# A change to a kernel

A Trainium2 kernel in raw Bass. Each change is traced through the code before it is run; then its result is given, and at the end why.

## The inputs

From the reference program:

~~~python
D_MODEL = 2048
BATCH = 1
SEQ = 256
DEPTH = 1
N_BRANCH = 4
BRANCH_WIDTH = D_MODEL // 4
LRU_WIDTH = BRANCH_WIDTH
LRU_BLOCKS = 8
LRU_BLOCK_DIM = LRU_WIDTH // LRU_BLOCKS
LRU_CONV = 4
LRU_C = 8.0
POOL_WIDTH = BRANCH_WIDTH
POOL_WINDOWS = (2, 4, 8, 16)
POOL_GROUPS = 4
POOL_GROUP_DIM = POOL_WIDTH // POOL_GROUPS
SCONV_WIDTH = BRANCH_WIDTH
SCONV_K = 3
ATTN_HEADS = 8
HEAD_DIM = BRANCH_WIDTH // ATTN_HEADS
ATTN_WIDTH = ATTN_HEADS * HEAD_DIM
Q_BLOCK = 128
D_FF = 4 * D_MODEL
EPS = 1e-6
IN_SIZES = (LRU_WIDTH, POOL_WIDTH, 3 * SCONV_WIDTH, 3 * ATTN_WIDTH, ATTN_HEADS, N_BRANCH * D_MODEL)
N_IN = sum(IN_SIZES)
HEAD_DIM_2 = 64
A_HEADS = 8
A_WIDTH = A_HEADS * HEAD_DIM_2
DILATED_PAIRS = ((128, 1), (512, 4), (2048, 16))
B_WIDTH = 512
CONV_WIDTH = 31
C_Q_HEADS = 16
C_KV_HEADS = 2
C_WIDTH = C_Q_HEADS * HEAD_DIM_2
C_WINDOW = 128
MIX_WIDTH = A_WIDTH + B_WIDTH + C_WIDTH
IN_WIDTH = sum(IN_WIDTHS)
D_FF_2 = -(-(8 * D_MODEL) // (3 * 256)) * 256
BLOCK = 128
def setup_inputs(seed=0):
    out = dict(first_inputs(seed))
    for name, value in second_inputs(seed + 1).items():
        if name != "x":
            out[name + "_2"] = value
    return out
def setup_inputs(seed=0):
    import zlib
    import numpy as np
    out = dict(_drawn_inputs(seed))
    spreads = {}
    factors = {'lru_br': 8.0,
     'lru_bi': 8.0,
     'q_norm_g': 4.522,
     'k_norm_g': 4.631,
     'norm1_g_2': 8.0,
     'a_q_g_2': 8.0,
     'a_k_g_2': 8.0,
     'conv_b_2': 26.001,
     'conv_ln_g_2': 45.395,
     'conv_ln_b_2': 43.936,
     'c_q_g_2': 8.0,
     'c_k_g_2': 8.0,
     'c_sinks_2': 129.716,
     'norm2_g_2': 6.291}
    for name, (base, spread) in spreads.items():
        noise = np.random.default_rng([zlib.crc32(name.encode()), seed]).standard_normal(out[name].shape)
        drawn = base * np.exp(spread * noise) if base else spread * noise
        out[name] = __import__('jax').numpy.asarray(drawn.astype(out[name].dtype))
    for name, factor in factors.items():
        out[name] = (out[name] * factor).astype(out[name].dtype)
    return out
~~~

## The kernel

This version passes the check below. Parts that the changes do not touch are left out, as marked.

~~~python
from contextlib import ExitStack
import numpy as np
import concourse.bass as bass
from concourse import mybir
F32 = mybir.dt.float32
F32R = mybir.dt.float32r
I32 = mybir.dt.int32
ALU = mybir.AluOpType
ACT = mybir.ActivationFunctionType
AX = mybir.AxisListType
P = 128
T = 256
MT = T // P
D = 2048
KT = D // P
NW = 512
UK = 4
# ... lines 18 to 21 left out
W = 512
CT = W // P
NB = 4
HEADS = 8
HD = 64
# ... lines 27 to 31 left out
LRU_TAPS, SC_TAPS, CONV_TAPS = 4, 3, 31
LP, PP, SP_, CP = LRU_TAPS - 1, 15, SC_TAPS - 1, CONV_TAPS - 1
# ... lines 34 to 36 left out
HEAD1 = [IN_XA, IN_POOL, IN_GC, IN_XC, IN_GB, IN_Q, IN_K, IN_V]
I2_AQ, I2_AK, I2_AV, I2_BU, I2_BG, I2_CQ0, I2_CQ1, I2_CKV = 0, 512, 1024, 1536, 2048, 2560, 3072, 3584
# ... lines 39 to 45 stand in the diff
    "AAADAAAA"
    + ("AAAA" + "DDDD") * 4
    + "DDDD"
    + "AAAA" + ("DDDD" + "AAAA") * 3 + "DDDD"
# ... lines 50 to 58 left out
def readers_before(run, who):
    return READERS[:run].count(who)
# ... lines 61 to 63 left out
def build(nc, t, out):
    ctx = ExitStack()
    with ctx:
        sem = lambda name: ctx.enter_context(nc.semaphore(name))
        base = -(-nc.sbuf_base // 32) * 32
        room = (nc.sbuf_usable_end - base) // KB - 1
        ctx.enter_context(nc.sbuf_tensor("arena", [P, room * 256], F32))
        def at(name, kb, shape, dtype=F32):
            return nc.alloc_sbuf_tensor_at(name, shape, dtype, offset=base + int(kb * KB))
# ... lines 73 to 84 left out
        c0 = 172
        ident = at("ident", c0, [P, P])
        tri = at("tri", c0 + 0.5, [P, P])
        ones = at("ones", c0 + 1, [P, P])
        mask = at("mask", c0 + 1.5, [P, T])
        par = at("par", c0 + 2.5, [P, CT, NPAR])
        bcast = at("bcast", c0 + 3.25, [P, NBC])
        f_raw = at("f_raw", c0 + 5, [P, KT, HEADS])
        steps = at("steps", c0 + 8, [P, 16], I32)
        f_hi = at("f_hi", c0 + 5.5, [P, KT, HEADS], F32R)
        f_lo = at("f_lo", c0 + 6, [P, KT, HEADS], F32R)
        smalls = at("smalls", c0 + 6.5, [P, 384])
        f_heads = at("f_heads", c0 + 8.25 + 21, [P, T])
        c1 = c0 + 8.25
# ... lines 99 to 111 left out
        rows_par = at("rows_par", 156, [P, W])
# ... lines 113 to 132 left out
        c2 = c1 + 39.5
        assert c2 <= room, (c2, room)
        qT = at("qT", c1, [P, HEADS, T])
        kT = at("kT", c1 + 8, [P, HEADS, T])
        scores = at("scores", c1 + 16, [P, NW])
        probs = at("probs", c1 + 18, [P, 2, NW])
        probsT = at("probsT", c1 + 22, [P, NW])
        acc = ctx.enter_context(nc.psum_tensor("acc", [P, 2, MT, NW], F32))
        tp = ctx.enter_context(nc.psum_tensor("tp", [P, 2, NW], F32))
# ... lines 142 to 149 stand in the diff
        silT = at("silT", c1, [P, CT, T])
        q_tok = at("q_tok", c1 + 12.5, [P, 2, MT, W])
        q2T = at("q2T", c1 + 20.5, [P, 2, CT, T])
        kv_tok = at("kv_tok", c1 + 28.5, [P, MT, 2 * P])
        k_dup = at("k_dup", c1 + 30.5, [P, MT, 2, 2, HD])
        kwT = at("kwT", c1 + 32.5, [P, 2, T])
        win_mask = at("win_mask", c1 + 34.5, [P, T])
        dil_mask = at("dil_mask", c1 + 35.5, [P, T])
        mult4 = at("mult4", c1 + 36.5, [P, P])
# ... lines 159 to 164 left out
        k_tok = at("k_tok", 156, [P, MT, W])
        kdT = at("kdT", 160, [P, CT, T])
        vd_sb = at("vd_sb", 164, [P, MT, W])
        squares2 = at("squares2", 168, [P, MT, W])
# ... lines 169 to 183 left out
        read_act = sem("read_act")
# ... lines 185 to 195 left out
        dve_own, pool_own = sem("dve_own"), sem("pool_own")
        consts, pads = sem("consts"), sem("pads")
        rc_ready = sem("rc_ready")
        rows_in, bc_in, f_in, sw_in = sem("rows_in"), sem("bc_in"), sem("f_in"), sem("sw_in")
        par_turned, par_ready = sem("par_turned"), sem("par_ready")
# ... lines 201 to 220 left out
        tp_free = [sem(f"tp_free{b}") for b in range(2)]
        h2_sq, h2_sum, h2_root, h2_scaled, h2_gained = [
# ... lines 223 to 229 stand in the diff
        sink_arg, sink_exp = sem("sink_arg"), sem("sink_exp")
        pads2, silu_done = sem("pads2"), sem("silu_done")
        merged_ready = sem("merged_ready")
        class Chain:
            def __init__(self, eng, s):
                self.eng, self.s, self.n = eng, s, 0
            def mark(self, ins):
                ins.then_inc(self.s, 1)
                self.n += 1
                return self.n
            def need(self, n):
                self.eng.wait_ge(self.s, n)
            def done(self, ins):
                self.need(self.mark(ins))
# ... lines 244 to 253 left out
        def load_unit(eng, group, j, w, kt, col, cols=NW):
            if not (isinstance(group, int) and group == 0):
                eng.wait_ge(lo_split, group * (UN * HV) + (j - RAW + 1) * HV)
            src = w[:, kt:kt + UK, col:col + cols] if isinstance(col, int) else w[:, kt:kt + UK, bass.ds(col, cols)]
            eng.dma_start(raw[:, j, :, 0:cols], src).then_inc(landed[j], 16)
        halves = [slice(h * (UK // HV), (h + 1) * (UK // HV)) for h in range(HV)]
        def hi_unit(eng, group, j, cols=NW):
# ... lines 261 to 263 left out
            for half in range(HV):
                k = halves[half]
                eng.activation(whi[:, j % SPL, k, 0:cols], raw[:, j, k, 0:cols], ACT.Copy).then_inc(hi_split, 1)
# ... lines 267 to 287 left out
        def pair_free(eng, run, i=0, runs_a=0, runs_d=0):
# ... lines 289 to 293 left out
            eng.wait_ge(read_act if who == "A" else read_dve, count * MT + (i * (step * MT) if step else 0))
        def turn(eng, src, before):
            for m in range(MT):
                if not (isinstance(before, int) and before == 0):
                    eng.wait_ge(op_lo, before + m - 1)
# ... lines 299 to 301 left out
        def turned_hi(eng, before, hi, kt):
            for m in range(MT):
                eng.wait_ge(turned, before + m + 1)
                eng.activation(hi[:, kt:kt + CT, m * P:(m + 1) * P],
                               tp[:, m].rearrange("p (c t) -> p c t", c=CT), ACT.Copy).then_inc(op_hi, 1)
        def turned_lo(eng, before, hi, lo, kt):
            for m in range(MT):
                eng.wait_ge(op_hi, before + m + 1)
                eng.tensor_tensor(lo[:, kt:kt + CT, m * P:(m + 1) * P],
                                  tp[:, m].rearrange("p (c t) -> p c t", c=CT),
# ... lines 312 to 317 left out
        R_HEAD2, R_OUT2, R_PAIR0, R_DOWN0, R_LOOP2 = 76, 84, 96, 102, 106
        T_XN4, T_HID2 = 66, 74
# ... lines 320 to 331 stand in the diff
        def tp_use(name):
            b = int(name in TP1)
            return b, (TP0, TP1)[b].index(name)
# ... lines 335 to 346 left out
        attentions = [Attention(
            0, lambda h: qT[0:AUG, h, :], lambda h: kT[0:AUG, h, :], lambda h, kt: v_sb[:, kt, h * HD:(h + 1) * HD],
            lambda tile: tp[:, tile], (scores, probs, probsT), (negmax, rowsum, rinv), mask)]
        def windowed(a):
            return Attention(
                a, lambda h: pair_of(q2T[:, a - 1], h), lambda h: kwT[(h % 2) * HD:(h % 2 + 1) * HD, a - 1, :],
                lambda h, kt: kv_tok[:, kt, P + (a - 1) * HD:P + a * HD], lambda tile: tp[:, 0],
                (scores2, probs2, probsT2), [x[:, a - 1] for x in (negmax2, rowsum2, rinv2)], win_mask,
                (nsink[:, (a - 1) * HEADS:a * HEADS], sink_e[:, a - 1]))
        attentions += [windowed(1), windowed(2), Attention(
            3, lambda h: pair_of(q2T[:, 0], h), lambda h: pair_of(kdT, h),
            lambda h, kt: vd_sb[:, kt, h * HD:(h + 1) * HD], lambda tile: tp[:, 0],
            (scores2, probs2, probsT2), [x[:, 2] for x in (negmax2, rowsum2, rinv2)], dil_mask)]
        def same(x, width):
            return lambda m: [x[:, m, 0:width].rearrange("p (h d) -> p h d", d=HD)]
        NORMS2 = [(run, src, gain, same(src, W), W) for run, src, gain in (
            (HEAD2.index(I2_CQ0), q_tok[:, 0], B_CQG), (HEAD2.index(I2_CQ1), q_tok[:, 1], B_CQG),
# ... lines 364 to 370 stand in the diff
        MID_TURNS2 = {29: ("q30", 3, q_tok[:, 0], 0), 30: ("q31", 3, q_tok[:, 0], 1)}
        TURNED2 = {15: q2T[:, 0], 16: q2T[:, 0], 24: q2T[:, 1], 25: q2T[:, 1], 29: q2T[:, 0], 30: q2T[:, 0],
# ... lines 373 to 382 left out
        def chunk(n, width=NW):
            return slice(n * width, (n + 1) * width) if isinstance(n, int) else bass.ds(n * width, width)
        def head_view(x):
            return x.rearrange("p (a b d) -> p b a d", b=2, d=HD)
        @block.sync
        def _(sp):
            def rows_load():
                for r, name in ((R_CONV, "lru_conv_w"), (R_SC, "sconv_w"), (R_CONV2, "conv_w_2")):
                    w = t[name][0]
                    sp.dma_start(rows_par[r:r + w.shape[0], :], w).then_inc(rows_in, 16)
                for r, name in ((R_CONVB, "lru_conv_b"), (R_BR, "lru_br"), (R_BI, "lru_bi"), (R_LAM, "lru_lambda"),
# ... lines 394 to 403 stand in the diff
                sp.wait_ge(pads, 2)
                for dst, name in ((wr_sb, "lru_wr"), (wi_sb, "lru_wi")):
                    for b in range(2):
                        sp.dma_start(dst[b * HD:(b + 1) * HD, :, b * HD:(b + 1) * HD],
                                     t[name][0, b::2].rearrange("h i j -> i h j")).then_inc(sw_in, 16)
                sp.dma_start(pw_sb[:, :, :], t["pool_w"][0].rearrange("g i j -> i g j")).then_inc(sw_in, 16)
            for j in range(UN):
                sp.dma_start(gainB[:, chunk(j)], t["norm_mix_g"][0, chunk(j)].partition_broadcast(P)).then_inc(x_in[j], 16)
                sp.dma_start(xres[:, :, chunk(j)],
# ... lines 413 to 476 left out
        def _(pool):
# ... lines 478 to 502 left out
            for g in range(CT):
                src, dst, width = xpT[:, g, :], pool_a, 1
                while width < 2 << g:
                    lo = 2 * width - 1
                    own.done(pool.tensor_tensor(dst[:, lo:], src[:, lo:], src[:, lo - width:PP + T - width], ALU.add))
                    src, dst, width = dst[:, :], (pool_b if dst is pool_a else pool_a), 2 * width
# ... lines 509 to 530 left out
            def merge(n):
                for k in range(1, NB):
                    run = R_GATE0 + n * 2 * NB + NB + k
                    pool.wait_ge(read_dve, readers_before(run + 1, "D") * MT)
                    if k > 1:
                        pool.wait_ge(merged_ready, n * (NB - 1) + k - 1)
                    pool.tensor_tensor(xres[:, :, chunk(n)], xres[:, :, chunk(n)], stage[:, :, :],
                                       ALU.add).then_inc(merged_ready, 1)
            for n in range(UN):
                merge(n)
            def gained(run, n, gain=gainB):
                pool.wait_ge(read_dve, readers_before(run + 1, "D") * MT)
# ... lines 543 to 545 left out
            def squares(run, i=0):
                for m in range(MT):
                    pool.wait_ge(read_act, i * (UN * MT) + readers_before(run, "A") * MT + m + 1)
# ... lines 549 to 560 left out
            pool.memset(hT[:, :, 0:CP], 0.0).then_inc(pads2, 1)
# ... lines 562 to 574 left out
                               pattern=[[1, P]], channel_multiplier=-1).then_inc(masks_ready, 1)
            pool.affine_select(out=far[:, :], in_=far[:, :], compare_op=ALU.is_ge, fill=0.0, base=-1,
# ... lines 577 to 591 stand in the diff
                    for o in dst(m):
# ... lines 593 to 629 stand in the diff
                    pool.wait_ge(turned, T_XN4 + n * MT)
                gained(R_OUT2 + 2 * UN + n, n, gain2)
        @block.scalar
        def _(act):
            def evac(run, out, func=ACT.Copy, done=None, cols=NW):
                act.wait_ge(units_used, UN * (run + 1) if done is None else done)
                for m in range(MT):
                    act.activation(out(m), acc[:, run % 2, m, 0:cols], func, scale=rstd[:, m:m + 1]).then_inc(read_act, 1)
            def relu_evac(run, done):
                evac(run, lambda m: stage[:, m, :], ACT.Relu, done)
            def side_copy(n, out):
                act.wait_ge(side_turned, n + 1)
                rows = out.shape[0]
                act.activation(out, tp[0:rows, n % 2].rearrange("p (c t) -> p c t", c=CT), ACT.Copy).then_inc(side_read, 1)
# ... lines 644 to 646 left out
            def norm_squares(norm, n):
                act.wait_ge(x_in[n], 32)
                if norm or n:
                    act.wait_ge(sq_done, (norm * UN + n) * MT)
# ... lines 651 to 653 left out
            def norm_root(norm):
                act.wait_ge(msq_done, norm + 1)
# ... lines 656 to 659 left out
            def exps(a, g):
                tile, heads = GROUPS[g]
                width = (tile + 1) * P
# ... lines 663 to 693 left out
            def side(s):
# ... lines 695 to 749 left out
                if s == 26:
                    head_root_of(0)
                    act.wait_ge(pool_mm, 1)
                    for c in range(CT):
                        act.activation(opB_hi[:, CT + c, :], sd[:, c // 2, (c % 2) * T:(c % 2 + 1) * T], ACT.Copy,
                                       scale=par[:, c, R_PSCALE:R_PSCALE + 1]).then_inc(y_hi, 1)
# ... lines 756 to 817 left out
            for c in range(UN):
                for j in range(UN):
                    hi_unit(act, G_UP0 + c, j)
                    if j == 0 and c == 0:
                        act.wait_ge(read_dve, readers_before(R_UP0, "D") * MT)
# ... lines 823 to 835 left out
            with act.Fori(0, 3) as i:
                for r in range(2 * UN):
                    g = i * 8 + (G_DLOOP + r)
                    for j in range(UN):
# ... lines 840 to 843 left out
                        if up >= 0 and j == 2:
                            before = T_HID + (up if r == 0 else UN + up) * MT
                            turned_hi(act, i * (UN * MT) + before, opA_hi, up * CT)
            for n in range(UN):
                for j in range(UN):
# ... lines 849 to 853 left out
                    if n and j == 0:
                        act.wait_ge(read_dve, readers_before(R_DLAST + n, "D") * MT)
                        norm_squares(2, n - 1)
                    if n and j == 2:
# ... lines 858 to 867 stand in the diff
                kt = MIX_KT[a]
                act.activation(opA_hi[:, kt:kt + CT, m * P:(m + 1) * P], tp[:, b].rearrange("p (c t) -> p c t", c=CT),
                               ACT.Copy).then_inc(mix_hi, 1)
            EVAC2 = [lambda m: u_sb[:, m, :], lambda m: sig_sb[:, m, :], lambda m: q_tok[:, 0, m, :],
                     lambda m: kv_tok[:, m, :], lambda m: q_tok[:, 1, m, :], lambda m: q_tok[:, 0, m, :],
                     lambda m: k_tok[:, m, :], lambda m: vd_sb[:, m, :]]
            def side2(s):
                if s == 0:
                    act.wait_ge(read_dve, readers_before(R_HEAD2, "D") * MT)
# ... lines 877 to 879 left out
                    turned_hi(act, T_XN3 + 3 * MT, opB_hi, 3 * CT)
                if s == 10:
# ... lines 882 to 889 stand in the diff
                    tp_copy("y0", y_tok[:, 0, :].rearrange("p (c t) -> p c t", c=CT))
                    tp_copy("y1", y_tok[:, 1, :].rearrange("p (c t) -> p c t", c=CT))
# ... lines 892 to 899 stand in the diff
                    for c in range(CT):
                        act.activation(silT[:, c, :], silT[:, c, :], ACT.Silu, bias=par[:, c, R_LNB:R_LNB + 1],
                                       scale=par[:, c, R_LNG:R_LNG + 1]).then_inc(silu_done, 1)
                    act.wait_ge(silu_done, CT)
                if s == 31:
                    act.activation(opA_hi[:, K_CONV:K_CONV + CT, :], silT[:, :, :], ACT.Copy).then_inc(conf_hi, 1)
# ... lines 906 to 908 left out
                if s in (14, 18, 22, 26, 30):
                    n = (s - 14) // 4
                    act.wait_ge(h2_sum, n + 1)
                    act.activation(hroot[:, :], hsum[:, :], ACT.Sqrt).then_inc(h2_root, 1)
                if s == 27:
                    act.wait_ge(ln_var, 1)
# ... lines 915 to 929 stand in the diff
                for a in attentions[1:]:
                    attention_side(a, s)
                if s % UN == 0 and 0 < s <= 8 * UN:
                    r = s // UN - 1
                    if r == 0:
                        act.wait_ge(rstd_done, 3)
# ... lines 936 to 941 stand in the diff
                    turned_hi(act, T_XN4 + (s - 47) * MT, opB_hi, (s - 47) * CT)
                if 46 <= s <= 49:
                    n = s - 46
                    act.wait_ge(read_dve, readers_before(R_OUT2 + 2 * UN + n + 1, "D") * MT)
# ... lines 946 to 948 left out
            for u in range(12 * UN):
                hi_unit(act, G_HEAD2 + u // UN, u % UN, head2_cols(HEAD2[u // UN]) if u < 8 * UN else NW)
                side2(u)
            def gate_evac(run, done, i=0):
                act.wait_ge(read_dve, i * (2 * CH2_LOOP * MT) + readers_before(run, "D") * MT)
# ... lines 954 to 969 left out
            with act.Fori(0, 2) as i:
                for r in range(LOOP2_RUNS):
                    for j in range(UN):
# ... lines 973 to 976 left out
                        if r % 2 == 0 and 1 <= c <= CH2_LOOP and j == 2:
                            before = T_HID2 + (CH2_FIRST + c - 1) * MT
                            turned_hi(act, i * (CH2_LOOP * MT) + before, opA_hi, (c - 1) * CT)
        @block.tensor
        def _(pe):
# ... lines 982 to 1008 left out
            def qk(a, g):
                tile, heads = GROUPS[g]
                width = (tile + 1) * P
# ... lines 1012 to 1038 left out
                    pv(a, s - 4)
            def attention_mid(a, s):
                if 3 <= s - A0[a.set] < 3 + len(GROUPS):
# ... lines 1042 to 1048 stand in the diff
                    tr.then_inc(par_turned, 1)
                if s == 3:
                    pe.wait_ge(f_split, 2)
# ... lines 1052 to 1057 left out
                if s == 4:
# ... lines 1059 to 1063 left out
                    pe.wait_ge(read_act, 2)
                    stage_turn(0)
                if s == 8:
                    pe.wait_ge(read_act, 4)
# ... lines 1068 to 1085 left out
                if s == 20:
                    pe.wait_ge(read_act, 8)
# ... lines 1088 to 1191 left out
            def tp_turn(name, blocks):
                b, n = tp_use(name)
                if n:
                    pe.wait_ge(tp_free[b], n)
                for c, x in enumerate(blocks):
                    tr = pe.transpose(tp[:, b, c * P:(c + 1) * P], x, ident[:, :])
                tr.then_inc(tp_full[b], 1)
            def tp_read(name):
                b, n = tp_use(name)
                pe.wait_ge(tp_free[b], n + 1)
            def quarters(x):
                return [x[:, c * P:(c + 1) * P] for c in range(CT)]
            def mix_turn(name, a, m):
# ... lines 1205 to 1211 stand in the diff
                return lambda tile: tp_read(names[tile])
            def pv_wait(a):
                def wait(g):
                    tile = GROUPS[g][0]
                    pe.wait_ge(tp_free[0], tp_use(f"o{a.set}{tile}")[1])
                    if a.set == 3:
                        pe.wait_ge(read_act, readers_before(R_HEAD2 + len(HEAD2), "A") * MT)
                return wait
            def side2(s):
# ... lines 1221 to 1224 left out
                    for m in range(MT):
                        tp_turn(f"h{m}", quarters(stage[:, m, :]))
# ... lines 1227 to 1237 stand in the diff
                    pe.wait_ge(ln_done, s - 27)
                    tp_turn(f"n{s - 28}", quarters(y_tok[:, s - 28, :]))
# ... lines 1240 to 1261 left out
            for u, (kt, n, first, last) in enumerate(OUT2):
                run = R_OUT2 + (u - UN if u >= 2 * UN else n)
# ... lines 1264 to 1272 left out
            def hidden_turn(before, run, i=0):
                pe.wait_ge(read_dve, i * (2 * CH2_LOOP * MT) + readers_before(run + 1, "D") * MT)
# ... lines 1275 to 1295 left out
            with pe.Fori(0, 2) as i:
                for r in range(LOOP2_RUNS):
                    pairs = r < 2 * CH2_LOOP
                    c = r // 2
                    before = T_HID2 + CH2_FIRST * MT
# ... lines 1301 to 1310 left out
        def _(dve):
# ... lines 1312 to 1338 left out
            def taps(out, src, row, k0, k1, taps_n, ready=None):
                for k in range(k0, k1):
                    for c in range(CT):
                        w = par[:, c, row + k:row + k + 1]
                        x = src[:, c, k:k + T]
                        if k == 0:
                            b = par[:, c, R_CONVB:R_CONVB + 1] if row == R_CONV else 0.0
                            ins = dve.tensor_scalar(out[:, c, :], x, w, b, ALU.mult, ALU.add)
                        else:
                            own.need(tap_marks[c])
                            ins = dve.scalar_tensor_tensor(out[:, c, :], x, w, out[:, c, :], ALU.mult, ALU.add)
# ... lines 1350 to 1368 left out
            def score_step(a, g):
                tile, heads = GROUPS[g]
                width, n, c = (tile + 1) * P, len(heads), first_column(g)
# ... lines 1372 to 1375 left out
                dve.tensor_tensor(s_view, sd[:, 0, :].rearrange("p (h k) -> p h k", k=width),
                                  a.mask[:, T - width:T].unsqueeze(1).to_broadcast([P, n, width]), ALU.add).then_inc(s_ready, 1)
# ... lines 1378 to 1407 left out
                    normalise(a, 1)
            def side(s):
# ... lines 1410 to 1418 stand in the diff
                    own.need(marks[-1])
                    dve.reciprocal(recip_count[:, :, :], recip_count[:, :, :]).then_inc(rc_ready, 1)
                if s == 6:
                    dve.wait_ge(f_tok, 2)
                    z = ftok.rearrange("p (m h) -> p m h", m=MT)
                    own.done(dve.tensor_tensor(z, z, bcast[:, B_FB:B_FB + HEADS].unsqueeze(1).to_broadcast([P, MT, HEADS]), ALU.add))
# ... lines 1425 to 1430 stand in the diff
                    taps(lru_u, xaT, R_CONV, 0, 2, LRU_TAPS, u_ready)
                if s == 8:
# ... lines 1433 to 1444 left out
                if s == 11:
# ... lines 1446 to 1448 left out
                    dve.tensor_copy(q_aug[:, :, HD:HD + 1], cum.unsqueeze(2)).then_inc(f_cum, 2)
                    dve.tensor_scalar(k_aug[:, :, HD + 1:AUG], cum.unsqueeze(2), -1.0, None, ALU.mult).then_inc(f_cum, 2)
# ... lines 1451 to 1460 left out
                if s == 16:
                    dve.wait_ge(units_used, 16)
                    dve.wait_ge(read_act, 6)
# ... lines 1464 to 1509 left out
            def branch_part(n, k, run, done, i=0):
# ... lines 1511 to 1513 left out
                if k:
                    before = k - 1 if k > 1 else 0
# ... lines 1516 to 1587 left out
            with dve.Fori(0, 3) as i:
                for r in range(2 * UN):
                    for j in range(UN):
                        lo_unit(dve, i * (2 * UN) + (G_DLOOP + r), j)
                        up = UN - 1 if r == 0 else r - UN - 1
                        if j == 2 and up >= 0:
                            before = T_HID + (up if r == 0 else UN + up) * MT
# ... lines 1595 to 1604 left out
                    if n and j == 2:
                        turned_lo(dve, T_XN3 + (n - 1) * MT, opB_hi, opB_lo, (n - 1) * CT)
# ... lines 1607 to 1623 stand in the diff
                stat = lambda x: x[:, 0:MT * heads].rearrange("p (m h) -> p m h", m=MT)
                return src.rearrange("p m (h d) -> p m h d", d=HD), width, heads, stat
            def mix_turned_lo(name, a, m):
                b, n = tp_use(name)
                kt, tokens = MIX_KT[a], slice(m * P, (m + 1) * P)
                dve.wait_ge(mix_hi, [x for x in TP1 if x.startswith("mix")].index(name) + 1)
                dve.tensor_tensor(opA_lo[:, kt:kt + CT, tokens], tp[:, b].rearrange("p (c t) -> p c t", c=CT),
                                  opA_hi[:, kt:kt + CT, tokens].bitcast(F32), ALU.subtract).then_inc(tp_free[b], 1)
            def side2(s):
# ... lines 1633 to 1640 left out
                if s == 4:
# ... lines 1642 to 1648 left out
                    dve.scalar_tensor_tensor(near[:, :], mult16[:, :], float(np.log(1.5)), near[:, :],
                                             ALU.mult, ALU.add).then_inc(mults_ready, 1)
                    dve.scalar_tensor_tensor(far[:, :], mult16[:, :], float(np.log(2)), far[:, :],
                                             ALU.mult, ALU.add).then_inc(mults_ready, 1)
                    for a in range(2):
                        own.done(dve.tensor_scalar(
                            nsink[:, a * HEADS:(a + 1) * HEADS].rearrange("p (b a) -> p b a", b=2),
                            bcast[:, B_SINK + a * HEADS:B_SINK + (a + 1) * HEADS].rearrange("p (a b) -> p b a", b=2),
                            -1.0, None, ALU.mult))
                if s == 10:
                    for b in range(2):
                        dve.wait_ge(tp_free[b], 1)
# ... lines 1661 to 1666 stand in the diff
                    dve.wait_ge(h2_sq, n + 1)
                    own.done(dve.tensor_reduce(stat(hsum), squares2[:, :, 0:width].rearrange("p m (h d) -> p m h d", d=HD),
                                               AX.X, ALU.add))
                    dve.tensor_scalar(hsum[:, :], hsum[:, :], 1.0 / HD, EPS, ALU.mult, ALU.add).then_inc(h2_sum, 1)
                if s in (15, 19, 23, 27, 31):
                    n = (s - 15) // 4
                    x, width, heads, stat = head2_heads(n)
                    dve.wait_ge(h2_root, n + 1)
                    own.done(dve.reciprocal(hinv[:, :], hroot[:, :]))
                    dve.tensor_tensor(x, x, stat(hinv).unsqueeze(3).to_broadcast([P, MT, heads, HD]),
                                      ALU.mult).then_inc(h2_scaled, 1)
                if s == 26:
                    for name in ("y0", "y1"):
                        b, n = tp_use(name)
                        dve.wait_ge(tp_free[b], n + 1)
# ... lines 1682 to 1684 left out
                    dve.tensor_scalar(bn_var[:, :].unsqueeze(2), bn2[:, :, 1:2], EPS, None, ALU.add).then_inc(ln_var, 1)
# ... lines 1686 to 1742 left out
            with dve.Fori(0, 2) as i:
                for r in range(LOOP2_RUNS):
                    c = r // 2
                    for j in range(UN):
# ... lines 1747 to 1755 left out
                        if j == 2 and r % 2 == 0 and 1 <= c <= CH2_LOOP:
                            before = T_HID2 + (CH2_FIRST + c - 1) * MT
# ... lines 1758 to 1772 left out
~~~

## The check

Each version is built for the chip and then run in the instruction-level simulator with its race detector on. The run must end, and the outputs must be finite and agree with the reference within bounds. A version can fail by a data race, a semaphore race, a deadlock, NaN or inf, wrong values, a read of memory that it has not written, or a refusal by the build. The simulator fills memory that was never written with NaN and refuses most reads of bytes that still belong to an earlier tile.

## Change 1, to the kernel above

~~~diff
--- before.py
+++ after.py
@@ -39,7 +39,8 @@
 HEAD2 = [I2_BU, I2_BG, I2_CQ0, I2_CKV, I2_CQ1, I2_AQ, I2_AK, I2_AV]
 R_CONV, R_CONVB, R_BR, R_BI, R_LAM, R_PSCALE, R_SC = 0, 4, 5, 6, 7, 8, 9
 R_CONV2, R_CONV2B, R_LNG, R_LNB = 12, 43, 44, 45
-NPAR = 46
+R_AQG, R_CQG, R_AKG = 46, 47, 48
+NPAR = 49
 B_QG, B_KG, B_AQG, B_AKG, B_CQG, B_CKG, B_FB, B_SINK = 0, 64, 128, 192, 256, 320, 384, 392
 NBC = 408
 READERS = (
@@ -142,8 +143,8 @@
         sd = ctx.enter_context(nc.psum_tensor("sd", [P, 2, NW], F32))
         u_sb = at("u_sb", 156, [P, MT, W])
         sig_sb = at("sig_sb", 160, [P, MT, W])
-        tap_ring = [at("taps_a", 156, [P, 8, T]), at("taps_b", c1 + 24.5, [P, 4, T])]
-        TAPS = 12
+        tap_ring = at("tap_ring", 156, [P, 2, CT, T])
+        y2T = at("y2T", c1 + 24.5, [P, CT, T])
         hT = at("hT", c1, [P, CT, CP + T])
         yT = at("yT", c1 + 4.5, [P, CT, T])
         y_tok = at("y_tok", c1 + 8.5, [P, MT, W])
@@ -223,7 +224,7 @@
             sem("h2_" + n) for n in ("sq", "sum", "root", "scaled", "gained")]
         glu_ready, conv_dve = sem("glu_ready"), sem("conv_dve")
         tap_made = sem("tap_made")
-        tap_first, tap_added = sem("tap_first"), sem("tap_added")
+        tap_added = sem("tap_added")
         ln_var, ln_root, ln_done = sem("ln_var"), sem("ln_root"), sem("ln_done")
         mix_hi, conf_hi, conf_lo = sem("mix_hi"), sem("conf_hi"), sem("conf_lo")
         masks_raw, mults_ready, masks_ready = sem("masks_raw"), sem("mults_ready"), sem("masks_ready")
@@ -320,12 +321,8 @@
         LOOP2_RUNS, LOOP2_UNITS = 12, 12 * UN
         OUT2 = ([(k, n + m, k == K_CONV, k == K_WIN0) for n in (0, 2) for k in (K_CONV, K_WIN0) for m in range(2)]
                 + [(k, n, True, True) for k in (K_WIN1, K_DIL) for n in range(UN)])
-        TAPS_DVE = [0, 3, 7, 8, 9, 11, 11, 15, 17, 21, 22, 26, 28, CONV_TAPS]
-        TAPS_ACT = [1, 3, 6, 7, 8, 8, 9, 13, 16, 19, 22, 25, 28, CONV_TAPS]
-        def tap_product(k, c):
-            r = (k - 1) * 2 + c - 2
-            e = r % TAPS
-            return r, tap_ring[e // 8][:, e % 8, :]
+        TAPS_DVE = [0, 1, 2, 2, 3, 4, 5, 6, 7, 8, 9, 10, 11, 13]
+        TAPS_ACT = [13, 14, 16, 17, 18, 19, 20, 22, 24, 26, 28, 29, 30, CONV_TAPS]
         TP0 = ["h0", "y0"] + [f"o{a}{m}" for a in (1, 2, 3) for m in range(MT)]
         TP1 = ["h1", "q10", "q11", "k1", "y1", "q20", "q21", "n0", "q30", "n1", "q31", "mix10", "mix11",
                "k30", "k31", "mix20", "mix21", "mix30", "mix31"]
@@ -364,7 +361,6 @@
             (HEAD2.index(I2_AQ), q_tok[:, 0], B_AQG), (HEAD2.index(I2_AK), k_tok[:, :, :], B_AKG))]
         NORMS2.insert(1, (HEAD2.index(I2_CKV), kv_tok[:, :, 0:P], B_CKG,
                           lambda m: [k_dup[:, m, :, d, :] for d in range(2)], P))
-        GAINED2 = [MT, 3 * MT, 4 * MT, 5 * MT, 6 * MT]
         TURNS2 = {15: ("q10", 0, q_tok[:, 0], 0), 16: ("q11", 0, q_tok[:, 0], 1),
                   24: ("q20", 2, q_tok[:, 1], 0), 25: ("q21", 2, q_tok[:, 1], 1),
                   32: ("k30", 4, k_tok, 0), 33: ("k31", 4, k_tok, 1)}
@@ -394,10 +390,12 @@
                                 (R_PSCALE, "pool_scale"), (R_CONV2B, "conv_b_2"), (R_LNG, "conv_ln_g_2"),
                                 (R_LNB, "conv_ln_b_2")):
                     sp.dma_start(rows_par[r:r + 1, :], t[name]).then_inc(rows_in, 16)
+                for r, name in ((R_AQG, "a_q_g_2"), (R_CQG, "c_q_g_2"), (R_AKG, "a_k_g_2")):
+                    sp.dma_start(rows_par[r:r + 1, :].rearrange("p (h d) -> p h d", d=HD),
+                                 t[name].unsqueeze(1).to_broadcast([1, W // HD, HD])).then_inc(rows_in, 16)
             def broadcast_load():
                 sp.dma_start(f_raw[:, :, :], w_in[:, :, IN_F:IN_GATE]).then_inc(f_in, 16)
-                for c, name in ((B_QG, "q_norm_g"), (B_KG, "k_norm_g"), (B_AQG, "a_q_g_2"), (B_AKG, "a_k_g_2"),
-                                (B_CQG, "c_q_g_2"), (B_CKG, "c_k_g_2"), (B_FB, "forget_b"), (B_SINK, "c_sinks_2")):
+                for c, name in ((B_QG, "q_norm_g"), (B_KG, "k_norm_g"), (B_CKG, "c_k_g_2"), (B_FB, "forget_b"), (B_SINK, "c_sinks_2")):
                     n = t[name].shape[1]
                     sp.dma_start(bcast[:, c:c + n], t[name][0].partition_broadcast(P)).then_inc(bc_in, 16)
             def group_weights_load():
@@ -577,15 +575,9 @@
                                pattern=[[-1, P]], channel_multiplier=1).then_inc(masks_ready, 1)
             pool.wait_ge(masks_ready, 5)
             pool.tensor_tensor(dil_mask[:, 0:P], near[:, :], far[:, :], ALU.add).then_inc(masks_ready, 1)
-            def head2_squares(n):
-                run, src, _, _, width = NORMS2[n]
-                pool.wait_ge(read_act, readers_before(R_HEAD2 + run + 1, "A") * MT)
-                if n:
-                    pool.wait_ge(h2_sum, n)
-                pool.tensor_tensor(squares2[:, :, 0:width], src, src, ALU.mult).then_inc(h2_sq, 1)
-            def head2_gain(n):
-                _, src, gain, dst, width = NORMS2[n]
-                pool.wait_ge(h2_scaled, n + 1)
+            def window_keys():
+                _, src, gain, dst, width = NORMS2[1]
+                pool.wait_ge(h2_scaled, 2)
                 g = bcast[:, gain:gain + HD].unsqueeze(1).to_broadcast([P, width // HD, HD])
                 for m in range(MT):
                     x = src[:, m, :].rearrange("p (h d) -> p h d", d=HD)
@@ -593,37 +585,7 @@
                         pool.tensor_tensor(o, x, g, ALU.mult).then_inc(h2_gained, 1)
             pool.wait_ge(read_act, readers_before(R_HEAD2 + 2, "A") * MT)
             pool.tensor_tensor(stage[:, :, :], u_sb[:, :, :], sig_sb[:, :, :], ALU.mult).then_inc(glu_ready, 1)
-            pool.wait_ge(tp_free[0], 1)
-            pool.wait_ge(tp_free[1], 1)
-            pool.wait_ge(pads2, 1)
-            for c in (2, 3):
-                pool.tensor_scalar(yT[:, c, :], hT[:, c, 0:T], par[:, c, R_CONV2:R_CONV2 + 1],
-                                   par[:, c, R_CONV2B:R_CONV2B + 1], ALU.mult, ALU.add).then_inc(tap_first, 1)
-            def add_taps(k0, k1):
-                for k in range(k0, k1):
-                    for c in (2, 3):
-                        r, product = tap_product(k, c)
-                        pool.wait_ge(tap_made, r + 1)
-                        if k == 1:
-                            pool.wait_ge(tap_first, 2)
-                        else:
-                            pool.wait_ge(tap_added, r - 1)
-                        pool.tensor_tensor(yT[:, c, :], yT[:, c, :], product, ALU.add).then_inc(tap_added, 1)
-            add_taps(1, 6)
-            head2_squares(0)
-            add_taps(6, 8)
-            head2_gain(0)
-            head2_squares(1)
-            add_taps(8, 18)
-            head2_gain(1)
-            add_taps(18, 23)
-            head2_squares(2)
-            add_taps(23, CONV_TAPS)
-            head2_gain(2)
-            head2_squares(3)
-            head2_gain(3)
-            head2_squares(4)
-            head2_gain(4)
+            window_keys()
             pool.wait_ge(gain_in[2], 16)
             for n in range(UN):
                 if n:
@@ -858,10 +820,20 @@
                         turned_hi(act, T_XN3 + (n - 1) * MT, opB_hi, (n - 1) * CT)
             def evac2(r, out, func=ACT.Copy):
                 evac(R_HEAD2 + r, out, func, (G_HEAD2 + r + 1) * UN, head2_cols(HEAD2[r]))
-            def tp_copy(name, out, func=ACT.Copy):
+            def tp_copy(name, out, scale=1.0):
                 b, n = tp_use(name)
                 act.wait_ge(tp_full[b], n + 1)
-                act.activation(out, tp[:, b].rearrange("p (c t) -> p c t", c=CT), func).then_inc(tp_free[b], 1)
+                act.activation(out, tp[:, b].rearrange("p (c t) -> p c t", c=CT), ACT.Copy,
+                               scale=scale).then_inc(tp_free[b], 1)
+            def head_gain(norm):
+                r = {0: R_CQG, 2: R_CQG, 3: R_AQG, 4: R_AKG}[norm]
+                return par[:, 0, r:r + 1]
+            def head2_squares(n):
+                run, src, _, _, width = NORMS2[n]
+                act.wait_ge(read_act, readers_before(R_HEAD2 + run + 1, "A") * MT)
+                if n:
+                    act.wait_ge(h2_sum, n)
+                act.activation(squares2[:, :, 0:width], src, ACT.Square).then_inc(h2_sq, 1)
             def mix_turned_hi(name, a, m):
                 b, n = tp_use(name)
                 act.wait_ge(tp_full[b], n + 1)
@@ -882,8 +854,8 @@
                     tp_copy("h0", hT[:, :, CP:CP + P])
                     tp_copy("h1", hT[:, :, CP + P:CP + T])
                 if s - 2 in TURNS2:
-                    name, _, _, m = TURNS2[s - 2]
-                    tp_copy(name, TURNED2[s - 2][:, :, m * P:(m + 1) * P])
+                    name, norm, _, m = TURNS2[s - 2]
+                    tp_copy(name, TURNED2[s - 2][:, :, m * P:(m + 1) * P], head_gain(norm))
                 if s == 21:
                     tp_copy("k1", kwT[:, :, :].rearrange("p v (m t) -> p v m t", m=MT).rearrange("p v m t -> p (v m) t"))
                 if s == 25:
@@ -892,8 +864,8 @@
                 if s in (30, 31):
                     tp_copy(f"n{s - 30}", silT[:, :, (s - 30) * P:(s - 29) * P])
                 if s - 1 in MID_TURNS2:
-                    name, _, _, m = MID_TURNS2[s - 1]
-                    tp_copy(name, TURNED2[s - 1][:, :, m * P:(m + 1) * P])
+                    name, norm, _, m = MID_TURNS2[s - 1]
+                    tp_copy(name, TURNED2[s - 1][:, :, m * P:(m + 1) * P], head_gain(norm))
                 if s == 31:
                     b, n = tp_use("n1")
                     act.wait_ge(tp_free[b], n + 1)
@@ -915,15 +887,15 @@
                     act.activation(bn_root[:, :], bn_var[:, :], ACT.Sqrt).then_inc(ln_root, 1)
                 if 10 <= s < 9 + len(TAPS_ACT):
                     for k in range(TAPS_ACT[s - 10], TAPS_ACT[s - 9]):
-                        for c in (2, 3):
-                            r, product = tap_product(k, c)
-                            if r == 0:
-                                for b in range(2):
-                                    act.wait_ge(tp_free[b], 1)
-                                act.wait_ge(pads2, 1)
-                            if r >= TAPS:
-                                act.wait_ge(tap_added, r - TAPS + 1)
-                            act.activation(product, hT[:, c, k:k + T], ACT.Copy,
+                        e = k - TAPS_ACT[0]
+                        if e == 0:
+                            for b in range(2):
+                                act.wait_ge(tp_free[b], 1)
+                            act.wait_ge(pads2, 1)
+                        if e >= 2:
+                            act.wait_ge(tap_added, max(1, e - 2))
+                        for c in range(CT):
+                            act.activation(tap_ring[:, e % 2, c, :], hT[:, c, k:k + T], ACT.Copy,
                                            scale=par[:, c, R_CONV2 + k:R_CONV2 + k + 1]).then_inc(tap_made, 1)
                 if s - 2 in MIX2:
                     mix_turned_hi(*MIX2[s - 2])
@@ -936,6 +908,9 @@
                     if r == 1:
                         act.wait_ge(sq_done, 3 * UN * MT)
                     evac2(r, EVAC2[r], ACT.Sigmoid if r == 1 else ACT.Copy)
+                    for n in range(len(NORMS2)):
+                        if NORMS2[n][0] == r:
+                            head2_squares(n)
                 if s == LAST_MIX + 1:
                     mix_turned_hi("mix31", 3, 1)
                 if 47 <= s <= 50:
@@ -1042,7 +1017,7 @@
                     turn_probs(a, s - A0[a.set] - 3)
             def side(s):
                 if s == 2:
-                    pe.wait_ge(rows_in, 11 * 16)
+                    pe.wait_ge(rows_in, 14 * 16)
                     for c in range(CT):
                         tr = pe.transpose(sd[:, 0, c * NPAR:(c + 1) * NPAR], rows_par[0:NPAR, c * P:(c + 1) * P],
                                           ident[0:NPAR, 0:NPAR])
@@ -1205,7 +1180,7 @@
                 tp_read(f"o{a}{m}")
                 tp_turn(name, quarters(stage[:, m, :]))
             def qk_turn(name, norm, src, m):
-                pe.wait_ge(h2_gained, GAINED2[norm])
+                pe.wait_ge(h2_scaled, norm + 1)
                 tp_turn(name, quarters(src[:, m, :]))
             def qk_wait(a):
                 names = {1: ("k1", "k1"), 2: ("q20", "q21"), 3: ("k30", "k31")}[a.set]
@@ -1227,11 +1202,10 @@
                 if s in TURNS2:
                     qk_turn(*TURNS2[s])
                 if s == 19:
-                    pe.wait_ge(h2_gained, GAINED2[1])
+                    pe.wait_ge(h2_gained, 2 * MT)
                     tp_turn("k1", [k_dup[:, m, v].rearrange("p d e -> p (d e)") for v in range(2) for m in range(MT)])
                 if s == 23:
-                    pe.wait_ge(conv_dve, 2)
-                    pe.wait_ge(tap_added, 2 * (CONV_TAPS - 1))
+                    pe.wait_ge(conv_dve, 1)
                     for m in range(MT):
                         tp_turn(f"y{m}", [yT[:, c, m * P:(m + 1) * P] for c in range(CT)])
                 if s in (28, 29):
@@ -1410,9 +1384,9 @@
                 if s == 3:
                     dve.wait_ge(f_split, 1)
                     dve.tensor_tensor(f_lo[:, :, :], f_raw[:, :, :], f_hi[:, :, :].bitcast(F32), ALU.subtract).then_inc(f_split, 1)
-                    dve.wait_ge(bc_in, 8 * 16)
+                    dve.wait_ge(bc_in, 5 * 16)
                     dve.wait_ge(pads, 8)
-                    for g in (B_QG, B_AQG, B_CQG):
+                    for g in (B_QG,):
                         own.done(dve.tensor_scalar(bcast[:, g:g + HD], bcast[:, g:g + HD], HD ** -0.5, None, ALU.mult))
                     marks = [own.mark(dve.tensor_scalar(recip_count[:, g, :], steps[:, :], float(2 << g), None, ALU.min))
                              for g in range(CT)]
@@ -1425,6 +1399,8 @@
                     soft(ftok[:, :], sp_neg[:, :], sp_abs[:, :], f_abs)
                     dve.wait_ge(par_ready, 1)
                     soft(par[:, :, R_LAM], l_neg[:, :], l_abs[:, :], lam_abs)
+                    own.done(dve.tensor_scalar(par[:, 0, R_AQG:R_CQG + 1], par[:, 0, R_AQG:R_CQG + 1], HD ** -0.5,
+                                               None, ALU.mult))
                 if s == 7:
                     dve.wait_ge(side_read, 2)
                     dve.wait_ge(pads, 8)
@@ -1607,17 +1583,28 @@
             conv_marks = [0] * CT
             def conv_taps(k0, k1):
                 for k in range(k0, k1):
-                    for c in (0, 1):
+                    for c in range(CT):
                         w, x = par[:, c, R_CONV2 + k:R_CONV2 + k + 1], hT[:, c, k:k + T]
                         if k == 0:
                             ins = dve.tensor_scalar(yT[:, c, :], x, w, par[:, c, R_CONV2B:R_CONV2B + 1], ALU.mult, ALU.add)
                         else:
                             own.need(conv_marks[c])
                             ins = dve.scalar_tensor_tensor(yT[:, c, :], x, w, yT[:, c, :], ALU.mult, ALU.add)
-                        if k == CONV_TAPS - 1:
-                            ins.then_inc(conv_dve, 1)
-                        else:
-                            conv_marks[c] = own.mark(ins)
+                        conv_marks[c] = own.mark(ins)
+            def product_taps(k0, k1):
+                for k in range(k0, k1):
+                    e = k - TAPS_ACT[0]
+                    if e == 0:
+                        continue
+                    dve.wait_ge(tap_made, (e + 1) * CT)
+                    if e > 1:
+                        dve.wait_ge(tap_added, e - 1)
+                    before = tap_ring[:, 0] if e == 1 else y2T[:, :, :]
+                    dve.tensor_tensor(y2T[:, :, :], before, tap_ring[:, e % 2], ALU.add).then_inc(tap_added, 1)
+            def conv_sum():
+                own.need(conv_marks[CT - 1])
+                dve.wait_ge(tap_added, CONV_TAPS - TAPS_ACT[0] - 1)
+                dve.tensor_tensor(yT[:, :, :], yT[:, :, :], y2T[:, :, :], ALU.add).then_inc(conv_dve, 1)
             def head2_heads(n):
                 _, src, _, _, width = NORMS2[n]
                 heads = width // HD
@@ -1661,6 +1648,9 @@
                     dve.wait_ge(pads2, 1)
                 if 10 <= s < 9 + len(TAPS_DVE):
                     conv_taps(TAPS_DVE[s - 10], TAPS_DVE[s - 9])
+                    product_taps(TAPS_ACT[s - 10], TAPS_ACT[s - 9])
+                if s == 8 + len(TAPS_DVE):
+                    conv_sum()
                 if s in (13, 17, 21, 25, 29):
                     n = (s - 13) // 4
                     _, width, heads, stat = head2_heads(n)
~~~

### Trace

1. Hunks in order.
- Constants: R_AQG, R_CQG, R_AKG = 46, 47, 48; NPAR goes from 46 to 49, which resizes `par` and the PSUM transpose columns.
- Buffers: `tap_ring` [P,2,CT,T] at 156; `y2T` at c1+24.5 replaces `taps_b`.
- `tap_first` is gone.
- TAPS_DVE and TAPS_ACT are rewritten; `tap_product` is dropped.
- `GAINED2` is dropped.
- SP: three more row loads; three fewer broadcast loads.
- Pool: squares, three of the gain families and tap additions are removed; `window_keys` stays.
- ACT: `tp_copy` takes a scale; `head_gain` and `head2_squares` are added; products for taps 13 to 30, all four c.
- PE: rows_in 14*16; `qk_turn` waits h2_scaled; "k1" waits h2_gained 2*MT; y turns wait conv_dve 1.
- DVE: bc_in 5*16; scales par columns 46 and 47; new `product_taps` and `conv_sum`.

2. Counts for the loads. Old rows: 3 tap loads plus 8 single rows = 11, plus 3 = 14, matching `rows_in, 14 * 16`. The rows cover 0-3, 4-8, 9-11, 12-42, 43-45 and 46-48, so `rows_par[0:49]` is fully written. Broadcasts: q, k, ckg, forget, sinks = 5, matching `5 * 16`. Both agree.

3. Size of `par`. It is placed by `at("par", c0 + 2.5, [P, CT, NPAR])`, and the next buffer is `at("bcast", c0 + 3.25, ...)`. The gap is 0.75 KiB = 768 bytes. Before: 4*46*4 = 736 bytes, which fits. After: 4*49*4 = 784 bytes, which is 16 bytes past the gap. Fixed offsets alias without complaint, since u_sb, k_tok and tap_ring all share 156. So bytes 768 to 783 of `par` are also `bcast[:, 0:4]`.

Which elements? par[:, 3, 45] is flat index 3*49+45 = 192, byte 768. So par[:,3,45..48] (R_LNB of c=3, and the three gain columns of c=3) coincide with `bcast[:, 0:4]`, the first four entries of B_QG = 0, the q_norm_g gain.

4. Who writes those bytes, and is there an order? The broadcast DMA for "q_norm_g" writes bcast[:,0:64] and raises bc_in. The transposes land in `sd[:, 0, c * NPAR:(c + 1) * NPAR]` (196 columns, within one bank) and are then copied to `par`; the copy line is left out. It must include c=3, row 45, because silT's Silu reads `par[:, c, R_LNB...]` for every c.

The copy follows par_turned, which follows rows_in. Could the copy sit behind bc_in? The diff changes one bc_in wait, on DVE at s=3; any other wait for the old full count of 8*16 could no longer be met. Could DVE be the copier, after that wait? DVE's `side` is printed from s=3 to the par_ready wait at s=6, with no par copy in it. `side` starts just before that s=3 branch. Pool cannot read PSUM. That points to ACT, in code left out, waiting on par_turned. DMA completion is not ordered by SP issue order either: the Trainium skill's DMA page says only the completion semaphore orders a DMA's data. So the q_norm_g DMA write and the par copy write overlap in 16 bytes per partition with no printed semaphore joining them.

5. What follows in value terms? Either the copy replaces bcast[:,0:4] with LayerNorm bias and gain columns, or the broadcast lands later and par's LNB for c=3 becomes a q gain. DVE then multiplies `bcast[:, g:g + HD]` by HD**-0.5 at s=3, changing those same words. Both readers cannot be right under any order, so wrong values stand behind the race.

6. The tap ring on ACT and DVE. e = k-13 runs 0 to 17. At s=10 ACT writes e=0 in slot 0; at s=11, e=1 in slot 1, then e=2 in slot 0 after tap_added >= max(1,0) = 1. DVE's e=1 waits tap_made 8, reads slots 0 and 1, and raises tap_added to 1, so e=2 and e=3 may overwrite both. Middle: e=9 waits 7, and the sum for e=7 read slot 1 and raised 7. Last: e=17 waits 15. `conv_sum` waits 31-13-1 = 17, which is the final count. No cycle: ACT raises tap_made for e=1 before it blocks on e=2. The ring is safe.

7. y2T aliases q2T[:,1] (20.5+4 = 24.5). q2T[:,1] is first written by ACT at s=26, after tp_full of q20. PE turns q20 at s=24, after waiting `conv_dve, 1` at s=23, and conv_sum runs on DVE at s=22. That chain orders it. k_tok at 156 is evacuated at s=28, behind the same chain. The earlier u_sb and sig_sb read precedes glu_ready, the h turns and tp_free.

8. Squares. Runs 2,3,4,5,6 evacuate at s = 12,16,20,24,28. n=1 needs h2_sum 1, raised by DVE at s=13; n=4 needs 4, raised at s=25. DVE waits h2_sq 1 at s=13, raised by ACT at s=12. No deadlock. ACT Square on SBUF tensors is legal. Earlier users of squares2's bytes at 168 are left out.

9. Gains moved past the transpose. The rows repeat the 64 values across heads, so par[p,0,r] holds gain[p % 64], which fits partitions of two heads. `R_AQG:R_CQG + 1` scales 46 and 47 only, leaving the key gain unscaled, which is correct. These column-0 words lie well inside `par`. The h2_scaled counts, norm+1 = 1,3,4,5, are raised by s = 15,23,27,31, ahead of PE turns at 15,24,29,32. "k1" needs 2*MT = 4 increments; window_keys gives two m by two d = 4.

10. Weighing. Ring, squares and gains hold. The widened `par` does not: 784 bytes in a 768-byte place, overlapping a DMA destination. The race detector should meet two unordered writes (the broadcast DMA against the par copy) early in the run, before any output comparison. If some unseen wait orders them, the same overlap would show as wrong values. The forecast is a data race, with wrong values second.

Verdict before the run: it fails with a data race (chance of passing: 4 in 100).

### Result

The version failed with a data race.

~~~text
RaceCondition: Single-core race (core 0)
WRITE(par_65) without proper synchronization with prior op WRITE(bcast_66) which is DVE instruction #25, but this WRITE is only synchronized with DVE instructions through #23.
Prior Instruction I-13899 : DVE TensorScalarPtr wait:S[pads]>=8 out=[dt.float32@bcast_66_set:[[408, 128], [1, 64]]] in=[dt.float32@bcast_66_set:[[408, 128], [1, 64]], 0.125] op0=AluOpType.mult reverse0=False op1=AluOpType.bypass reverse1=False apply_transpose=False is_tensor_scalar_addr=False is_scalar_tensor_tensor=False is_tensor_tensor_scan=False negate_second_output=False  update:S[dve_own]++1
Current Instruction I-1676 : ACT Activation wait:S[par_turned]>=1 out=[dt.float32@par_65_set:[[196, 128], [1, 196]]] in=[dt.float32@sd_set:[[1024, 128], [1, 196]], 0, 1, 0] func=ActivationFunctionType.Copy  update:S[par_ready]++1
~~~

## Trying a fix

Step 3 found it: WRITE(par_65) is the ACT copy of 196 words, 784 bytes from `c0 + 2.5`, while bcast_66 starts 768 bytes on; step 4 took the broadcast DMA as the partner, but the message names DVE's 0.125 multiply. `NPAR = 49` set it off; `bcast` must start beyond `par`.

~~~diff
--- before.py
+++ after.py
@@ -90,5 +90,5 @@
         mask = at("mask", c0 + 1.5, [P, T])
         par = at("par", c0 + 2.5, [P, CT, NPAR])
-        bcast = at("bcast", c0 + 3.25, [P, NBC])
+        bcast = at("bcast", c0 + 3.28125, [P, NBC])
         f_raw = at("f_raw", c0 + 5, [P, KT, HEADS])
         steps = at("steps", c0 + 8, [P, 16], I32)
~~~

`par` ends at byte 3344 from `c0`; `bcast` now starts at byte 3360, a multiple of 32, and its 1632 bytes end at 4992, below `f_raw` at 5120. No printed buffer lies between. The risk is a left-out small buffer in those last bytes, or a second fault in the moved squares, gains or taps that the early race hid; the trace's counts for these hold, so passing is likely. Chance of passing: 85 in 100.

The patched version passed the check.

The pass confirms that moving `bcast` by 32 bytes removes the overlap; the version was not run on a chip. The patch cures the fault, adds no order and gives up no part of the change. `par` ends 16 bytes before `bcast`. That the bytes up to 4992 were free rested on left-out lines, and the pass shows no conflict there. Lowering `NBC` alone would not mend it: the `B_AQG`, `B_AKG` and `B_CQG` slots are no longer loaded but still take room, yet removing them would shorten `bcast` at its end, while the overlap is at its start.

## Why change 1 failed

The rule that decides is the message's: overlapping writes by two engines must be synchronised. Before the change nothing ordered these two either; they were safe because `par` took 4*46*4 = 736 bytes of its 768 and shared none with `bcast`. A chip could be harmed too: the Trainium skill's architecture page says engines run in parallel and meet only through semaphores, and here `R_LNB` and the q gain share words.

The trace in hindsight. The forecast was right. Step 3 decided it: 784 bytes in a 768-byte gap. Step 4 placed the copy on ACT by elimination, since its line is left out; the message confirms ACT and the `par_turned` wait.

Step 10 expected "the broadcast DMA against the par copy", but the reported earlier write is DVE's multiply, which step 5 had named for its values. Whether the DMA pair also races is not shown.

Step 5's "under any order" leaned on left-out readers of the q gain. The patched version changes only the offset of `bcast`, so its pass supports the ring, square and gain counts of steps 6, 8 and 9. Step 8 left open the earlier users of the bytes at 168; the pass found no fault there.

To carry over. When a change widens a buffer placed at a hand-written offset, multiply out its new bytes against the start of the next buffer, and repeat the sum for any neighbour that is moved to make room.
